# A change to a kernel

A Trainium2 kernel in Tile. Each change is traced through the code before it is run; then its result is given, and at the end why.

## The inputs

From the reference program:

~~~python
D_MODEL = 1024
BATCH = 1
SEQ = 512
DEPTH = 2
GRID_W = 64
CTX_LEN = 256
NORM_EPS = 1e-6
HEAD_DIM = 64
DIFF_HEADS = 4
DIFF_VDIM = 2 * HEAD_DIM
DIFF_WIDTH = DIFF_HEADS * DIFF_VDIM
DIFF_PROJ = 3 * DIFF_WIDTH
DIFF_SUBLN_EPS = 1e-5
Q_BLOCK = 128
ROPE_BASE = 10000.0
ROPE_AXIS_DIM = HEAD_DIM // 2
RWKV_HEADS = 8
RWKV_WIDTH = RWKV_HEADS * HEAD_DIM
DECAY_LORA = 64
ICLR_LORA = 64
GATE_LORA = 128
RWKV_PROJ = 3 * RWKV_WIDTH + DECAY_LORA + ICLR_LORA + GATE_LORA
RWKV_SPLITS = (RWKV_WIDTH, 2 * RWKV_WIDTH, 3 * RWKV_WIDTH, 3 * RWKV_WIDTH + DECAY_LORA, 3 * RWKV_WIDTH + DECAY_LORA + ICLR_LORA)
RWKV_GN_EPS = 64e-5
EVEN_PROJ = DIFF_PROJ + RWKV_PROJ
MIX_WIDTH = DIFF_WIDTH + RWKV_WIDTH
SSM_INNER = 2 * D_MODEL
SSM_HEAD_DIM = 64
SSM_HEADS = SSM_INNER // SSM_HEAD_DIM
SSM_GROUPS = 4
SSM_HEADS_PER_GROUP = SSM_HEADS // SSM_GROUPS
SSM_STATE = 128
SSM_CONV = 5
SSM_CHUNK = 128
SSM_CONV_CH = SSM_INNER + 2 * SSM_GROUPS * SSM_STATE
SSM_NORM_EPS = 1e-5
~~~

The reference program's inputs, by name, type and shape:

~~~text
x: float32 [1, 512, 1024]
c: float32 [1, 1024]
ctx: float32 [1, 256, 1024]
c_ctx: float32 [1024]
ada_w: float32 [2, 1024, 6144]
ada_b: float32 [2, 6144]
norm_mix: float32 [2, 1024]
norm_ffn: float32 [2, 1024]
ev_w_in: float32 [1, 1024, 3328]
ev_w_out: float32 [1, 1024, 1024]
diff_lambda: float32 [1, 4, 64]
diff_subln: float32 [1, 128]
rwkv_mu: float32 [1, 2, 1792]
rwkv_w0: float32 [1, 2, 512]
rwkv_w_up: float32 [1, 2, 64, 512]
rwkv_a0: float32 [1, 2, 512]
rwkv_a_up: float32 [1, 2, 64, 512]
rwkv_g_up: float32 [1, 128, 512]
rwkv_k_k: float32 [1, 512]
rwkv_k_a: float32 [1, 512]
rwkv_r_k: float32 [1, 8, 64]
rwkv_ln_w: float32 [1, 512]
rwkv_ln_b: float32 [1, 512]
ssm_w_in: float32 [1, 1024, 5184]
ssm_conv_w: float32 [1, 5, 3072]
ssm_conv_b: float32 [1, 3072]
ssm_dt_bias: float32 [1, 2, 32]
ssm_a_log: float32 [1, 2, 32]
ssm_d: float32 [1, 32]
ssm_norm_w: float32 [1, 2048]
ssm_w_out: float32 [1, 2048, 1024]
ffn_w_up: float32 [2, 1024, 5632]
ffn_conv_w: float32 [2, 3, 2816]
ffn_conv_b: float32 [2, 2816]
ffn_w_down: float32 [2, 2816, 1024]
final_norm: float32 [1024]
~~~

## The kernel

This version passes the check below. Parts that the changes do not touch are left out, as marked.

~~~python
import math
from contextlib import ExitStack
import numpy as np
import concourse.bass as bass
from concourse import mybir
F32 = mybir.dt.float32
F32R = mybir.dt.float32r
BF16 = mybir.dt.bfloat16
AF = mybir.ActivationFunctionType
ALU = mybir.AluOpType
AX = mybir.AxisListType
PSUM = bass.MemoryType.PSUM
DRAM = bass.MemoryType.DRAM
D = 1024
KD = 8
NCTX = 256
NLAT = 512
T = 768
# ... lines 19 to 21 left out
NH = 22
EPS = 1e-6
# ... lines 24 to 45 left out
def shape_constants():
# ... lines 47 to 58 left out
    tok = np.arange(NLAT)
# ... lines 60 to 65 left out
    put("rs", sign * np.sin(ang.astype(np.float64)))
    return c
def host_layout(inp):
# ... lines 69 to 75 left out
    for name, key in (
        ("ada_b", "ada_b"), ("norm_mix", "norm_mix"), ("norm_ffn", "norm_ffn"), ("final_norm", "final_norm"),
        ("mu", "rwkv_mu"), ("w0", "rwkv_w0"), ("a0", "rwkv_a0"), ("k_k", "rwkv_k_k"), ("k_a", "rwkv_k_a"),
# ... lines 79 to 88 left out
    cT = np.ascontiguousarray(np.stack([f["c"][0], f["c_ctx"]], axis=-1).reshape(KD, 128, 2).transpose(1, 0, 2))
    lora = np.concatenate([f["rwkv_w_up"][0], f["rwkv_a_up"][0]], axis=1).transpose(1, 0, 2)
    return {
        "xT": xT, "cT": cT, "par": par, "lamv": np.broadcast_to(f["diff_lambda"].reshape(1, 256), (128, 256)).copy(), "cst": shape_constants(),
        "ada_w": f["ada_w"], "ev_w_in": f["ev_w_in"][0], "ev_w_out": f["ev_w_out"][0],
        "lora": np.ascontiguousarray(lora), "g_up": f["rwkv_g_up"][0],
# ... lines 95 to 102 stand in the diff
    if dump is None:
        def dump(name, ap):
            return None
    def act(o, i, func, bias=0.0, scale=1.0, **kw):
        S.activation(out=o, in_=i, func=func, bias=bias, scale=scale, **kw)
    def tt(o, x, y, op):
        V.tensor_tensor(out=o, in0=x, in1=y, op=op)
    def ts(o, x, s1, op0, s2=None, op1=None):
        if op1 is None:
            V.tensor_scalar(out=o, in0=x, scalar1=s1, scalar2=None, op0=op0)
        else:
            V.tensor_scalar(out=o, in0=x, scalar1=s1, scalar2=s2, op0=op0, op1=op1)
    def stt(o, x, s, y, op0, op1):
        V.scalar_tensor_tensor(out=o, in0=x, scalar=s, in1=y, op0=op0, op1=op1)
    def split(hi, lo, src):
        act(hi, src, AF.Copy)
        tt(lo, src, hi.bitcast(F32), ALU.subtract)
    HALF = ((0, slice(0, 64), slice(64, 128)), (1, slice(64, 128), slice(0, 64)))
    MUL, ADD, SUB, MAX, MIN = ALU.mult, ALU.add, ALU.subtract, ALU.max, ALU.min
    with ExitStack() as es:
        cp = es.enter_context(tc.tile_pool(name="cp", bufs=1))
        wp = es.enter_context(tc.tile_pool(name="wp", bufs=2))
        pd = None
        wsp = None
        dr = es.enter_context(tc.tile_pool(name="dr", bufs=1, space=DRAM))
        par = cp.tile([128, NPAR], F32, name="par")
        cst = cp.tile([128, NCST - 1024], F32, name="cst")
        SY.dma_start(out=par, in_=a["par"])
        SY.dma_start(out=cst, in_=a["cst"][:, 0:NCST - 1024])
        def P(name, i=0, n=1):
            o, w = PCOLS[name]
            return par[:, o + i:o + i + n]
# ... lines 135 to 141 left out
        ones = small[:, 0:1]
        mod = cp.tile([128, 2, 48, 2], F32, name="mod")
        am = cp.tile([128, 2, 2, 8, 2], F32, name="am")
# ... lines 145 to 147 left out
        SY.dma_start(out=ct, in_=a["cT"])
        act(cs[:, :, 0:2], ct, AF.Silu)
        def wload(src, k, m):
            w = wsp.tile([128, 8, 128], F32, tag="ws", name="ws", bufs=3)
            SY.dma_start(out=w[:, 0:k, 0:m], in_=src.rearrange("(k p) m -> p k m", p=128))
            return w[:, 0:k, 0:m]
        def wsplit(src, k):
            w = wload(src, k, 128)
            hi = wsp.tile([128, 8, 128], F32R, tag="wh", name="wh")[:, 0:k, :]
            lo = wsp.tile([128, 8, 128], F32R, tag="wl", name="wl")[:, 0:k, :]
            split(hi, lo, w)
            return hi, lo
        def mm3(ps, whl, xhl, k0, nk, segs, first=True, last=True, xk0=0):
            wh, wl = whl
            xh, xl = xhl
            for k in range(nk):
                for j, (w, x) in enumerate(((wh, xh), (wh, xl), (wl, xh))):
                    for po, lo, hi in segs:
                        PE.matmul(ps[:, po:po + hi - lo], lhsT=w[:, k0 + k, :], rhs=x[:, xk0 + k, lo:hi],
                                  start=(first and k == 0 and j == 0), stop=(last and k == nk - 1 and j == 2))
        def mm3k(blocks, xhl, nk):
            xh, xl = xhl
            for k in range(nk) if isinstance(nk, int) else nk:
                for whl, dsts in blocks:
                    for j, (w, x) in enumerate(((whl[0], xh), (whl[0], xl), (whl[1], xh))):
                        for o, lo, hi in dsts:
                            PE.matmul(o, lhsT=w[:, k, :], rhs=x[:, k, lo:hi], start=(k == 0 and j == 0),
                                      stop=(k == KD - 1 and j == 2))
        DSEG = ((256, 0, NCTX), (512, NCTX, T))
        LSEG = ((512, 0, NLAT),)
        LSEG_OFF = ((512, NCTX, T),)
        def dense_ps():
            return pd.tile([128, 1024], F32, tag="d", name="dps")
        def ada_out(ps, layer, b0):
# ... lines 182 to 184 left out
            tt(mod[:, layer, b0:b0 + 4, :],
               ps[:, 128:256].rearrange("p (g c) -> p g c", g=4)[:, :, 0:2],
               P("ada_b", layer * 48 + b0, 4).unsqueeze(2).to_broadcast([128, 4, 2]), ADD)
        def ada(layer, blocks, psf, pool):
            for b0 in blocks:
                ps = psf()
                src = a["ada_w"][layer][:, b0 * 128:(b0 + 4) * 128].rearrange("(k p) m -> p k m", p=128)
                for k0 in range(0, KD, 2):
                    w = pool.tile([128, 2, 512], F32, tag="aws", name="aws", bufs=8)
                    SY.dma_start(out=w, in_=src[:, k0:k0 + 2, :])
                    for k in range(2):
                        for g in range(4):
                            PE.matmul(ps[32 * g:32 * g + 32, 0:128], lhsT=cs[:, k0 + k, :], rhs=w[:, k, g * 128:(g + 1) * 128],
                                      start=(k0 + k == 0), stop=(k0 + k == KD - 1))
                ada_out(ps, layer, b0)
        def prep_am(layer, which, pname, k0=0, n=8):
            b0 = 8 + 24 * which + k0
            stt(am[:, layer, which, k0:k0 + n], mod[:, layer, b0:b0 + n, :], 1.0,
                P(pname, layer * 8 + k0, n).unsqueeze(2).to_broadcast([128, n, 2]), ADD, MUL)
        def rsqrt_small(v, n, pool=None):
# ... lines 205 to 210 left out
            ts(t, t, -0.5, MUL, 1.5, ADD)
            tt(r, r, t, MUL)
            return r
        def bcast_rows(ps, off, r, nt):
            for i in range(nt):
                PE.matmul(ps[:, off + i * 128:off + (i + 1) * 128], lhsT=r[:, i:i + 1].to_broadcast([128, 128]),
                          rhs=ident, start=True, stop=True)
        def bcast_heads(ps, off, r, nt):
            for i in range(nt):
                for e in range(2):
                    PE.matmul(ps[64 * e:64 * e + 64, off + i * 128:off + (i + 1) * 128],
                              lhsT=r[:, 2 * i + e:2 * i + e + 1].to_broadcast([128, 64]), rhs=ident, start=True, stop=True)
        def norm_rows(x, sqf, n, nk, col, scale, eps, ps=None, pool=None):
            nt = n // 128
            if ps is None:
                ps = dense_ps()
            for k in range(nk):
                sq = sqf(k)
                act(sq, x(k), AF.Square)
                for i in range(nt):
                    PE.matmul(ps[:, 16 * i:16 * i + 1], lhsT=sq[:, i * 128:(i + 1) * 128], rhs=col,
                              start=(k == 0 and i == 0), stop=(k == nk - 1 and i == nt - 1))
            v = (pool or wp).tile([128, 48], F32, tag="rsv", name="rsv", bufs=2)[:, 0:nt]
            ts(v, ps[:, 0:16 * nt].rearrange("p (i c) -> p i c", c=16)[:, :, 0], scale, MUL, eps, ADD)
            r = rsqrt_small(v, nt, pool)
# ... lines 236 to 273 stand in the diff
        gd = dr.tile([128, 4, T], F32, name="gd")
        rwd = dr.tile([128, 4, T], F32, name="rwd")
        ePO, PO = ExitStack(), []
        def outw(m, k0):
# ... lines 278 to 285 stand in the diff
            pr0 = e0.enter_context(tc.tile_pool(name="pr0", bufs=1))
            wa = pr0.tile([128, 2, T], F32, name="wa")
            G.memset(wa, 0.0)
            lora = pr0.tile([128, 2, 512], F32, name="lora")
            with ExitStack() as e1:
                pd = e1.enter_context(tc.tile_pool(name="pd", bufs=2, space=PSUM))
                wsp = e1.enter_context(tc.tile_pool(name="wsp", bufs=2))
                p0 = e1.enter_context(tc.tile_pool(name="p0", bufs=1))
                pp = e1.enter_context(tc.tile_pool(name="pp", bufs=2, space=PSUM))
                hh = p0.tile([128, KD, T], F32R, name="hh")
# ... lines 296 to 313 stand in the diff
                    SY.dma_start(out=lora, in_=a["lora"])
                    first_ps = [dense_ps(), dense_ps()]
                    mm3k([(w, [(ps[:, po:po + hi - lo], lo, hi) for po, lo, hi in DSEG]) for w, ps in zip(first_w, first_ps)],
                         (hh, hl), KD)
                    first_ps = dict(zip((8, 4), first_ps))
                dump("mod0", mod[:, 0, 0:16, :])
                dump("h0", hh.bitcast(F32))
                dump("h0l", hl.bitcast(F32))
                if stop == "h0":
                    return
                hs = (hh, hl)
                p0 = e1.enter_context(tc.tile_pool(name="p0b", bufs=1))
                rot = p0.tile([128, 1024], F32, name="rot")
                SY.dma_start(out=rot, in_=a["cst"][:, NCST - 1024:NCST])
# ... lines 328 to 330 left out
                SY.dma_start(out=lsrc[:, 0:256], in_=a["lamv"])
# ... lines 332 to 336 left out
                tt(lam[:, 4:5], lam[:, 3:4], lam[:, 2:3], SUB)
                lam_init = 0.8 - 0.6 * math.exp(0.0)
                ts(lam[:, 5:6], lam[:, 4:5], -lam_init, ADD)
                nlam = lam[:, 5:6]
                subw = p0.tile([128, 1], F32, name="subw")
                ts(subw, P("subln"), 1.0 - lam_init, MUL)
                def proj0(m, base):
                    if base == 0 and m in first_ps:
                        return first_ps.pop(m)
                    ps = dense_ps()
                    w = wsplit(a["ev_w_in"][:, base + m * 128:base + (m + 1) * 128], KD)
                    mm3(ps, w, hs, 0, KD, DSEG)
                    return ps
                def rope(ps, nm):
                    o = p0.tile([128, T], F32, tag=nm, name=nm, bufs=2)
                    act(o[:, 0:NCTX], ps[:, 256:512], AF.Copy)
                    sh = p0.tile([128, NLAT], F32, tag="rsh", name="rsh", bufs=1)
                    V.stream_shuffle(sh, ps[:, 512:1024], [(i + 16) % 32 for i in range(32)])
                    tt(o[:, NCTX:T], ps[:, 512:1024], rot[:, 0:512], MUL)
                    tt(sh, sh, rot[:, 512:1024], MUL)
                    tt(o[:, NCTX:T], o[:, NCTX:T], sh, ADD)
                    return o
                def tr_evac(src_cols, hi, lo):
                    n = len(src_cols)
                    ps = pp.tile([128, 512], F32, tag="t", name="tps", bufs=1)
# ... lines 362 to 380 left out
                def softmax_units(qs, ks, q0, nq, nk, vbase, aTh, aTl):
# ... lines 382 to 385 left out
                    for m, own, oth in HALF:
                        off = m * nk
# ... lines 388 to 408 left out
                def attention(h, qs, ks, vT):
# ... lines 410 to 414 left out
                    for q0, nqt, nk, o0 in ((0, 2, 256, 0), (256, 4, T, 256)):
# ... lines 416 to 419 left out
                        po = pp.tile([128, 512], F32, tag="t", name="tps", bufs=1)
# ... lines 421 to 426 left out
                    rs = norm_rows(lambda k: ot, lambda k: p0.tile([128, T], F32, tag="sqa", name="sqa", bufs=1),
                                   T, 1, ones, 1.0 / 128, 1e-5, ps=pp.tile([128, 1536], F32, tag="s", name="s", bufs=1)[:, 0:1024])
# ... lines 429 to 456 left out
                for j in (4, 5, 6, 7, 0, 1, 2, 3, 8, 9, 10, 11):
# ... lines 458 to 464 left out
                    if j == 7:
                        ps = pp.tile([128, 1536], F32, tag="s", name="s", bufs=1)
                        for m, kr in enumerate(krs):
                            sq = p0.tile([128, T], F32, tag="sqa", name="sqa", bufs=1)
# ... lines 469 to 495 left out
            with ExitStack() as e2:
                pw = e2.enter_context(tc.tile_pool(name="pw", bufs=1))
# ... lines 498 to 500 left out
                ZB, EB, AB, CA = 12, 1, 3, 10
# ... lines 502 to 537 left out
                first = {}
# ... lines 539 to 624 left out
                def invert(mt):
# ... lines 626 to 644 left out
                    for st_ in range(2):
                        for u2 in range(2):
# ... lines 647 to 657 left out
                            for i in range(2):
                                dst, src = (dt_[B1[i], us, :], mp[B1[i]]) if st_ == 0 else (mt[B0[i], us, 32:64], mp[B0[i]])
# ... lines 660 to 766 left out
                def finish(tq, q, n_):
                    xps = (gps, fps)[n_ % 2]
                    y = yts[tq // 256 * 256][:, :, tq % 256:tq % 256 + 128]
                    yc = xps()
                    for m in range(4):
                        PE.matmul(yc[:, m, :], lhsT=cen, rhs=y[:, m, :], start=True, stop=True)
                    sq = pw.tile([128, 4, 128], F32, tag="kb", name="sq", bufs=ZB)
                    act(sq, yc, AF.Square)
                    tt(y, yc, q[:, :, 1, :], MUL)
                    ps = xps()
                    for m in range(4):
                        PE.matmul(ps[:, 0, 2 * m:2 * m + 2], lhsT=sq[:, m, :], rhs=bd[:, ::64], start=(m == 0), stop=(m == 3))
                    v = wp.tile([128, 48], F32, tag="rsv", name="rsv", bufs=2)[:, 0:8]
                    ts(v, ps[:, 0, 0:8], 1.0 / 64, MUL, 64e-5, ADD)
                    r = rsqrt_small(v, 8)
                    ps = xps()
                    bcast_heads(ps.rearrange("p m t -> p (m t)"), 0, r, 4)
                    tt(y, y, ps, MUL)
                    tt(y, y, q[:, :, 0, :], ADD)
                    SY.dma_start(out=rwd[:, :, tq:tq + 128], in_=y)
# ... lines 787 to 804 left out
                def ada_gen():
                    loads = [(layer, b0, k0) for layer, lo in ((0, 16), (1, 0)) for b0 in range(lo, 48, 4) for k0 in range(0, KD, 2)]
                    ws = {}
                    def load(i):
                        if i < len(loads):
                            layer, b0, k0 = loads[i]
                            src = a["ada_w"][layer][:, b0 * 128:(b0 + 4) * 128].rearrange("(k p) m -> p k m", p=128)
# ... lines 812 to 831 left out
                def att_part(ath, atl, m):
                    wh, wl = outw(m, 0)
# ... lines 834 to 848 left out
                for gi in range(3):
# ... lines 850 to 859 left out
                    for c in range(4):
# ... lines 861 to 868 left out
                        if gi == 2:
                            done = {0: (0, 128), 1: (), 2: (512, 384), 3: (640, 256)}[c]
                            for tq in done:
                                finish(tq, finish_pre(tq), tq // 128)
# ... lines 873 to 875 left out
                        if gi == 1 and c == 3:
# ... lines 877 to 880 left out
                            po = ePO.enter_context(tc.tile_pool(name="po", bufs=1, side="right"))
                            PO.append(po)
                            ath = po.tile([128, 4, T], F32R, name="ath")
                            atl = po.tile([128, 4, T], F32R, name="atl")
                            for k in range(4):
                                f = po.tile([128, T], F32, tag="xp", name="xp", bufs=2)
                                SY.dma_start(out=f, in_=attd[:, k, :])
                                split(ath[:, k, :], atl[:, k, :], f)
                        if gi == 2:
                            att_part(ath, atl, 2 * c)
                            att_part(ath, atl, 2 * c + 1)
                    cks, mt = nxt, nmt
                if stop == "rwkv":
                    dump("rw", rwd)
                    dump("mod", mod)
                    return
# ... lines 897 to 921 stand in the diff
                    cw = [P("ffn_cw", layer * 66 + i * 22 + j) for i in range(3)]
                    act(t, ps[:, off:1024], AF.Identity, bias=P("ffn_cb", layer * 22 + j), scale=cw[1])
                    for c, lo, hi in segs:
                        stt(t[:, lo + 1:hi], ps[:, off + lo:off + hi - 1], cw[0], t[:, lo + 1:hi], MUL, ADD)
                        stt(t[:, lo:hi - 1], ps[:, off + lo + 1:off + hi], cw[2], t[:, lo:hi - 1], MUL, ADD)
# ... lines 927 to 945 stand in the diff
            split(dst[0][:, k, :], dst[1][:, k, :], f)
# ... lines 947 to 953 stand in the diff
                mix = (pm.tile([128, 4, T], F32R, name="mh"), pm.tile([128, 4, T], F32R, name="ml"))
                for k in range(4):
# ... lines 956 to 978 stand in the diff
            pxl = es.enter_context(tc.tile_pool(name="pxl", bufs=1, side="right"))
            xl = pxl.tile([128, KD, NLAT], F32, name="xl")
            for m in range(KD):
                G.tensor_copy(out=xl[:, m, :], in_=x[:, m, NCTX:T])
            with ExitStack() as e:
                pd = e.enter_context(tc.tile_pool(name="pd3", bufs=2, space=PSUM))
                ps_ = e.enter_context(tc.tile_pool(name="ps3", bufs=4, space=PSUM))
                wsp = e.enter_context(tc.tile_pool(name="wsp3", bufs=2, side="right"))
                ph = e.enter_context(tc.tile_pool(name="ph", bufs=1, side="right"))
                h1 = (ph.tile([128, KD, T], F32R, name="h1h"), ph.tile([128, KD, T], F32R, name="h1l"))
                ch = ph.tile([128, NLAT], F32R, name="ch")
                eh = ph.tile([128, NLAT], F32R, name="eh")
# ... lines 991 to 997 left out
                for d, nm in ((0, "triu"), (1, "tril")):
                    ts(mneg[:, d], C(nm), 2.0 ** 100, MUL, -2.0 ** 100, ADD)
# ... lines 1000 to 1002 left out
                ts(cwh, P("conv_w", 0, 120), 0.5, MUL)
                ts(cbh, P("conv_b", 0, 24), 0.5, MUL)
                pa = e.enter_context(tc.tile_pool(name="pa", bufs=1, side="right"))
                WIN = a["ssm_w_in"]
                def sps():
                    return ps_.tile([128, 512], F32, tag="s", name="sps")
                def wsplit_g(w):
                    hi = wsp.tile([128, 8, 128], F32R, tag="wh", name="wh", bufs=2)
                    lo = wsp.tile([128, 8, 128], F32R, tag="wl", name="wl", bufs=2)
# ... lines 1012 to 1014 left out
                    G.tensor_tensor(out=lo, in0=w, in1=hi.bitcast(F32), op=SUB)
                    return hi, lo
                def wload_g(src, k, m):
                    w = wsp.tile([128, 8, 128], F32, tag="ws", name="ws", bufs=2)
                    w = w.rearrange("p k m -> p (k m)")[:, 0:k * m].rearrange("p (k m) -> p k m", m=m)
                    SY.dma_start(out=w, in_=src.rearrange("(k p) m -> p k m", p=128))
                    return w
                XS = ((256, 0, NCTX), (512, NCTX, T))
                def conv_silu(ps, segs, ci, cv, o):
                    for off, n in segs:
                        o_ = 0 if off == segs[0][0] else segs[0][1]
                        v = cv[:, o_:o_ + n]
                        act(v, ps[:, off:off + n], AF.Identity, bias=cbh[:, ci:ci + 1], scale=cwh[:, 48 + ci:49 + ci])
                        for i in (0, 1, 3, 4):
                            s_ = i - 2
                            a0, a1 = max(0, -s_), n - max(0, s_)
                            stt(v[:, a0:a1], ps[:, off + a0 + s_:off + a1 + s_], cwh[:, i * 24 + ci:i * 24 + ci + 1], v[:, a0:a1], MUL, ADD)
                    act(o, cv, AF.Tanh)
                    stt(o, o, 1.0, cv, ADD, MUL)
                XF, SZ, BF, CF, GY, GN = {}, {}, {}, {}, {}, {}
                def cv_tile():
                    return pa.tile([128, T], F32, tag="cv", name="cv", bufs=1)
                def item_x(j):
# ... lines 1038 to 1040 left out
                    return dict(src=WIN[:, 2048 + j * 128:2176 + j * 128], k=KD, m=128, evac=evac, dst="dense", seg=XS)
                def item_b(g):
# ... lines 1043 to 1045 left out
                    return dict(src=WIN[:, 4096 + g * 128:4224 + g * 128], k=KD, m=128, evac=evac, dst="dense", seg=XS)
                def item_c(g):
                    def evac(ps):
                        CF[g] = pa.tile([128, NLAT], F32, tag="cf", name="cf", bufs=2)
                        conv_silu(ps, ((512, 512),), 20 + g, cv_tile()[:, 0:NLAT], CF[g])
                    return dict(src=WIN[:, 4608 + g * 128:4736 + g * 128], k=KD, m=128, evac=evac, dst="dense", seg=((512, NCTX, T),))
                def item_z(j):
                    def evac(ps):
                        SZ[j] = pa.tile([128, NLAT], F32, tag="sz", name="sz", bufs=2)
                        act(SZ[j], ps[:, 512:1024], AF.Tanh, scale=0.5)
                        stt(SZ[j], SZ[j], 1.0, ps[:, 512:1024], ADD, MUL)
                    return dict(src=WIN[:, j * 128:(j + 1) * 128], k=KD, m=128, evac=evac, dst="dense", seg=((512, NCTX, T),))
                def item_o(g, m0):
# ... lines 1059 to 1068 stand in the diff
                        gh, gl = GN[it["out"]]
                        for k in range(4):
                            for j, (w, x) in enumerate(((wh, gh), (wh, gl), (wl, gh))):
                                PE.matmul(ps[:, 512 * h:512 * h + 512], lhsT=w[:, k, h * 128:(h + 1) * 128], rhs=x[k],
                                          start=(k == 0 and j == 0), stop=(k == 3 and j == 2))
                        return
                    xh, xlo = h1
                    for k in range(4 * h, 4 * h + 4):
                        for j, (w, x) in enumerate(((wh, xh), (wh, xlo), (wl, xh))):
                            for po, lo, hi in it["seg"]:
                                PE.matmul(ps[:, po:po + hi - lo], lhsT=w[:, k, :], rhs=x[:, k, lo:hi],
                                          start=(k == 0 and j == 0), stop=(k == KD - 1 and j == 2))
                def load_item(it):
                    if it is not None and "raw" not in it and "w" not in it:
                        it["raw"] = wload_g(it["src"], it["k"], it["m"])
                def split_item(it):
                    if it is not None and "w" not in it:
                        load_item(it)
                        it["w"] = wsplit_g(it["raw"])
                def dense_stream(items):
                    prev = None
                    for n, it in enumerate(items):
                        nxt = items[n + 1] if n + 1 < len(items) else None
                        nx2 = items[n + 2] if n + 2 < len(items) else None
                        split_item(it)
                        load_item(nxt)
                        ps = dense_ps()
                        mm_half(it, ps, 0)
                        if prev is not None:
                            prev[0]["evac"](prev[1])
                        yield
                        split_item(nxt)
                        load_item(nx2)
                        mm_half(it, ps, 1)
                        prev = (it, ps)
                        yield
                    prev[0]["evac"](prev[1])
                def dt_chain(pt, psd):
                    n = T // 2
                    def tl(nm):
                        return pt.tile([128, n], F32, name=nm)
# ... lines 1110 to 1114 left out
                    act(na, P("a_log"), AF.Exp)
                    ts(na, na, -1.0, MUL)
# ... lines 1117 to 1194 left out
                def scan(u):
# ... lines 1196 to 1265 left out
                    def ex_act(h, pss):
                        exs = []
                        for d in range(2):
                            ix = d * 32 + h0 + h
                            x_ = pb.tile([128, 512], F32, tag="ex", name="ex", bufs=2)
# ... lines 1271 to 1275 left out
                    def m_of(exs):
                        m_ = pb.tile([128, 512], F32, tag="m_", name="m_", bufs=3)
# ... lines 1278 to 1332 left out
                    m0 = m_of(x0)
# ... lines 1334 to 1342 left out
                    d0 = yd_mm(0, (m0, m1))
# ... lines 1344 to 1357 left out
                    if jj == 1:
                        psn = sps()
                        for x4 in range(4):
                            sq = pb.tile([128, 512], F32, tag="t%d" % (x4 % 2), name="t")
                            act(sq, GY[4 * g + x4], AF.Square)
                            for i in range(4):
                                PE.matmul(psn[:, 16 * i:16 * i + 1], lhsT=sq[:, i * 128:(i + 1) * 128], rhs=ones,
# ... lines 1365 to 1367 left out
                        ts(v, psn[:, 0:64].rearrange("p (i c) -> p i c", c=16)[:, :, 0], 1.0 / 512, MUL, 1e-5, ADD)
                        r_ = rsqrt_small(v, 4)
                        psb = sps()
                        bcast_rows(psb, 0, r_, 4)
                        yield
                        his, los = [], []
                        for x4 in range(4):
                            j = 4 * g + x4
                            gv = GY[j]
                            gl = pb.tile([128, 512], F32R, tag="gl", name="gl", bufs=4)
                            gh = pb.tile([128, 512], F32R, tag="gh", name="gh", bufs=4)
                            stt(gv, gv, P("norm_w", j), psb, MUL, MUL)
                            act(gh, gv, AF.Copy)
                            tt(gl, gv, gh.bitcast(F32), SUB)
# ... lines 1382 to 1388 stand in the diff
                with tc.tile_pool(name="pn", bufs=1, side="right") as pn:
                    wdt = pn.tile([128, 8, 192], F32, name="wdt")
                    wd = [pn.tile([128, 8, 192], F32R, name="wd%d" % i) for i in range(2)]
                    G.memset(wdt[:, :, 0:64], 0.0)
# ... lines 1393 to 1409 stand in the diff
                    g, jj = divmod(u, 2)
                    its = []
                    if u > 0:
                        its += [item_z(2 * u), item_z(2 * u + 1)]
                    if u < 7:
# ... lines 1415 to 1417 left out
                    if g > 0 and jj == 0 and g < 3:
                        its += [item_o(g - 1, m0) for m0 in range(0, KD, 2)]
                    if u == 7:
                        its += [item_o(2, m0) for m0 in range(0, KD, 2)]
                    units.append(its)
                counts = [2 * len(its) for its in units]
                dg_ = dense_stream(pre + [it for its in units for it in its])
                with tc.tile_pool(name="pt", bufs=1) as pt:
                    dtg = dt_chain(pt, psd)
                    next(dtg)
                    first_items[0]["evac"](psx[0])
                    next(dtg)
                    first_items[1]["evac"](psx[1])
# ... lines 1431 to 1438 left out
                    for _ in range(3):
                        next(dg_)
                pb_ = e.enter_context(tc.tile_pool(name="pb", bufs=1, side="right"))
                PT["pb"] = pb_
                for u in range(8):
# ... lines 1444 to 1451 left out
                            done += 1
                        if i < n - 1:
                            next(dg_, None)
                    for _ in sg_:
                        pass
# ... lines 1457 to 1466 stand in the diff
            dump("xa1", xl)
        with ExitStack() as e:
# ... lines 1469 to 1488 stand in the diff
    import concourse.tile as _tile
    from concourse.bass_utils import run_bass_kernel_spmd as _run
    arrays = {f"in_{k}": v for k, v in host_layout(inputs).items()}
    nc = _bacc.Bacc("TRN2", target_bir_lowering=False, num_devices=1)
    aps = {k[3:]: nc.dram_tensor(k, v.shape, mybir.dt.from_np(v.dtype), kind="ExternalInput").ap() for k, v in arrays.items()}
# ... lines 1494 to 1498 left out
    return np.ascontiguousarray(o.transpose(2, 1, 0)).reshape(1, NLAT, D)
~~~

## The check

Each version is built for the chip and then run in the instruction-level simulator with its race detector on. The run must end, and the outputs must be finite and agree with the reference within bounds. A version can fail by a data race, a semaphore race, a deadlock, NaN or inf, wrong values, a read of memory that it has not written, or a refusal by the build. The simulator fills memory that was never written with NaN and refuses most reads of bytes that still belong to an earlier tile. Tile gives a tile its slot at its first write; tiles of one tag take their slots in the order in which the code first writes them, while other ready work may be reordered; a deadlock over slots is found when the kernel is built.

## Change 1, to the kernel above

~~~diff
--- before.py
+++ after.py
@@ -95,8 +95,9 @@
         "ssm_w_in": f["ssm_w_in"][0], "ssm_w_out": f["ssm_w_out"][0],
         "ffn_w_up": f["ffn_w_up"], "ffn_w_down": f["ffn_w_down"],
     }
-SEG_ALL = ((1, 0, NCTX), (0, NCTX, T))
+SEG_ALL = ((0, NCTX, T), (1, 0, NCTX))
 SEG_LAT = ((0, 0, NLAT),)
+SEG_HALF = ((0, 0, 256), (0, 256, 512))
 def build(tc, a, out, dump=None, stop=None):
     nc = tc.nc
     V, S, G, PE, SY = nc.vector, nc.scalar, nc.gpsimd, nc.tensor, nc.sync
@@ -236,38 +237,37 @@
             bcast_rows(ps, 1024 - n, r, nt)
             return ps[:, 1024 - n:1024]
         class SqSum:
-            def __init__(self, pool, n):
-                self.pool, self.n, self.k = pool, n, 0
-                self.acc = pool.tile([128, n], F32, tag="nacc", name="nacc", bufs=1)
+            def __init__(self, pool, lo, hi, nm=""):
+                self.pool, self.lo, self.hi, self.nm, self.first = pool, lo, hi, nm, True
+                self.acc = pool.tile([128, hi - lo], F32, tag="nacc" + nm, name="nacc", bufs=1)
             def add(self, xk):
-                if self.k == 0:
+                xk = xk[:, self.lo:self.hi]
+                if self.first:
                     act(self.acc, xk, AF.Square)
                 else:
-                    sq = self.pool.tile([128, self.n], F32, tag="nsq", name="nsq", bufs=2)
+                    sq = self.pool.tile([128, self.hi - self.lo], F32, tag="nsq" + self.nm, name="nsq", bufs=2)
                     act(sq, xk, AF.Square)
                     tt(self.acc, self.acc, sq, ADD)
-                self.k += 1
-            def finish(self, ps=None):
-                nt = self.n // 128
-                if ps is None:
-                    ps = dense_ps()
+                self.first = False
+            def finish(self, sums, rows):
+                nt = (self.hi - self.lo) // 128
                 for i in range(nt):
-                    PE.matmul(ps[:, 16 * i:16 * i + 1], lhsT=self.acc[:, i * 128:(i + 1) * 128], rhs=ones,
+                    PE.matmul(sums[:, 16 * i:16 * i + 1], lhsT=self.acc[:, i * 128:(i + 1) * 128], rhs=ones,
                               start=(i == 0), stop=(i == nt - 1))
                 v = wp.tile([128, 48], F32, tag="rsv", name="rsv", bufs=2)[:, 0:nt]
-                ts(v, ps[:, 0:16 * nt].rearrange("p (i c) -> p i c", c=16)[:, :, 0], 1.0 / D, MUL, EPS, ADD)
+                ts(v, sums[:, 0:16 * nt].rearrange("p (i c) -> p i c", c=16)[:, :, 0], 1.0 / D, MUL, EPS, ADD)
                 r = rsqrt_small(v, nt)
-                bcast_rows(ps, 1024 - self.n, r, nt)
-                return ps[:, 1024 - self.n:1024]
-        def modulate(pool, x, h, rs, layer, which, segs, n, ks=range(KD)):
+                bcast_rows(rows, 0, r, nt)
+                return rows
+        def modulate(pool, x, h, rs, r0, layer, which, segs, ks=range(KD)):
             hh, hl = h
             for k in ks:
-                u = pool.tile([128, n], F32, tag="nu", name="nu", bufs=2)
                 for c, lo, hi in segs:
+                    u = pool.tile([128, 512], F32, tag="nu", name="nu", bufs=3)[:, 0:hi - lo]
                     b = mod[:, layer, 24 * which + k, c:c + 1]
-                    stt(u[:, lo:hi], x[:, k, lo:hi], am[:, layer, which, k, c:c + 1], rs[:, lo:hi], MUL, MUL)
-                    act(hh[:, k, lo:hi], u[:, lo:hi], AF.Identity, bias=b)
-                    stt(hl[:, k, lo:hi], u[:, lo:hi], b, hh[:, k, lo:hi].bitcast(F32), ADD, SUB)
+                    stt(u, x[:, k, lo:hi], am[:, layer, which, k, c:c + 1], rs[:, lo - r0:hi - r0], MUL, MUL)
+                    act(hh[:, k, lo:hi], u, AF.Identity, bias=b)
+                    stt(hl[:, k, lo:hi], u, b, hh[:, k, lo:hi].bitcast(F32), ADD, SUB)
         projd = dr.tile([4, 128, 4, T], F32, name="projd")
         attd = dr.tile([128, 4, T], F32, name="attd")
         xd = dr.tile([128, KD, T], F32, name="xd")
@@ -278,8 +278,8 @@
             src = a["ev_w_out"][k0 * 128:(k0 + 4) * 128, m * 128:(m + 1) * 128]
             w = PO[0].tile([128, 4, 128], F32, tag="ow", name="ow", bufs=2)
             SY.dma_start(out=w, in_=src.rearrange("(k p) m -> p k m", p=128))
-            hi = PO[0].tile([128, 4, 128], F32R, tag="oh", name="oh", bufs=2)
-            lo = PO[0].tile([128, 4, 128], F32R, tag="ol", name="ol", bufs=2)
+            hi = PO[0].tile([128, 4, 128], F32R, tag="oh", name="oh", bufs=4)
+            lo = PO[0].tile([128, 4, 128], F32R, tag="ol", name="ol", bufs=4)
             split(hi, lo, w)
             return hi, lo
         with ExitStack() as e0:
@@ -296,18 +296,19 @@
                 hl = p0.tile([128, KD, T], F32R, name="hl")
                 with tc.tile_pool(name="px", bufs=1) as px:
                     x = px.tile([128, KD, T], F32, name="x")
-                    nsq = SqSum(px, T)
+                    nsq = SqSum(px, 0, T)
                     for k in range(KD):
                         SY.dma_start(out=x[:, k, :], in_=a["xT"][:, k, :])
                         nsq.add(x[:, k, :])
-                    rs = nsq.finish(pp.tile([128, 1536], F32, tag="s", name="s", bufs=1)[:, 0:1024])
+                    rs = pp.tile([128, 1536], F32, tag="s", name="s", bufs=1)
+                    rs = nsq.finish(rs[:, 0:256], rs[:, 512:1280])
                     def t_ps():
                         return pp.tile([128, 512], F32, tag="t", name="tps", bufs=1)
                     first_w = []
                     for k0 in (0, 4):
                         ada(0, (k0, 8 + k0), t_ps, px)
                         prep_am(0, 0, "norm_mix", k0, 4)
-                        modulate(px, x, (hh, hl), rs, 0, 0, SEG_ALL, T, range(k0, k0 + 4))
+                        modulate(px, x, (hh, hl), rs, 0, 0, 0, SEG_ALL, range(k0, k0 + 4))
                         if k0 == 0:
                             for m in (8, 4):
                                 first_w.append(wsplit(a["ev_w_in"][:, m * 128:(m + 1) * 128], KD))
@@ -897,25 +898,38 @@
         def residual(x, ps, layer, gidx, m, segs, off):
             for c, lo, hi in segs:
                 stt(x[:, m, lo:hi], ps[:, off + lo:off + hi], mod[:, layer, gidx * 8 + m, c:c + 1], x[:, m, lo:hi], MUL, ADD)
-        def ffn(layer, x, nsq, segs, n, msegs, pool, after):
+        def norm_start(pool, norms, x, hs, layer, which, banks, segs, blocks):
+            for sn, seg, sums, rows in zip(norms, segs, (banks[1][:, 256:320], banks[1][:, 320:352]),
+                                           (banks[0][:, 0:segs[0][2] - segs[0][1]], banks[1][:, 0:256])):
+                rs = sn.finish(sums, rows)
+                modulate(pool, x, hs, rs, seg[1], layer, which, (seg,))
+                for k in range(KD):
+                    for f in blocks:
+                        f(k, seg[1], seg[2])
+        def dense_block(whl, hs, ps, off):
+            def f(k, lo, hi):
+                for j, (w, x) in enumerate(((whl[0], hs[0]), (whl[0], hs[1]), (whl[1], hs[0]))):
+                    PE.matmul(ps[:, off + lo:off + hi], lhsT=w[:, k, :], rhs=x[:, k, lo:hi],
+                              start=(k == 0 and j == 0), stop=(k == KD - 1 and j == 2))
+            return f
+        def ffn(layer, x, norms, segs, nsegs, n, msegs, pool, after):
             off = 1024 - n
             hs = (pool.tile([128, KD, n], F32R, name="fhh"), pool.tile([128, KD, n], F32R, name="fhl"))
             up = a["ffn_w_up"][layer]
             dn = a["ffn_w_down"][layer]
             def upw(col):
                 return wsplit(up[:, col * 128:(col + 1) * 128], KD)
-            def dests(ps):
-                return [(ps[:, po:po + hi - lo], lo, hi) for po, lo, hi in msegs]
             def up1(col):
                 ps = dense_ps()
-                mm3k([(upw(col), dests(ps))], hs, KD)
+                mm3(ps, upw(col), hs, 0, KD, msegs)
                 return ps
             w0, w1 = upw(NH), upw(0)
-            modulate(pool, x, hs, nsq.finish(), layer, 1, segs, n)
             ps0, ps1 = dense_ps(), dense_ps()
-            mm3k([(w0, dests(ps0)), (w1, dests(ps1))], hs, KD)
+            rsp = dense_ps()
+            norm_start(pool, norms, x, hs, layer, 1, (rsp[:, 512:1024], rsp[:, 0:512]), nsegs, [dense_block(w0, hs, ps0, off), dense_block(w1, hs, ps1, off)])
             for j0, j1 in ((0, 8), (8, 16), (16, 22)):
                 acts = []
+                nk = j1 - j0
                 for j in range(j0, j1):
                     ps = up1(NH + j) if j else ps0
                     t = pool.tile([128, n], F32, tag="fg", name="fg", bufs=2)
@@ -927,19 +941,40 @@
                     act(t, t, AF.Silu)
                     ps = up1(j) if j else ps1
                     tt(t, t, ps[:, off:1024], MUL)
-                    ah = pool.tile([128, n], F32R, tag="ah", name="ah", bufs=12)
-                    al = pool.tile([128, n], F32R, tag="al", name="al", bufs=12)
+                    ah = pool.tile([128, T], F32R, tag="ah", name="ah", bufs=12)[:, 0:n]
+                    al = pool.tile([128, T], F32R, tag="al", name="al", bufs=12)[:, 0:n]
                     split(ah, al, t)
                     acts.append((ah, al))
+                def down(ps, whl, lo, hi):
+                    for k, (ah, al) in enumerate(acts):
+                        for j, (w, x_) in enumerate(((whl[0], ah), (whl[0], al), (whl[1], ah))):
+                            PE.matmul(ps[:, off + lo:off + hi], lhsT=w[:, k, :], rhs=x_[:, lo:hi],
+                                      start=(k == 0 and j == 0), stop=(k == nk - 1 and j == 2))
+                held = []
                 for m in range(KD):
-                    ps = dense_ps()
-                    wh, wl = wsplit(dn[j0 * 128:j1 * 128, m * 128:(m + 1) * 128], j1 - j0)
-                    for k, (ah, al) in enumerate(acts):
-                        mm3(ps, (wh[:, k:k + 1], wl[:, k:k + 1]), (ah.unsqueeze(1), al.unsqueeze(1)), 0, 1, msegs,
-                            first=(k == 0), last=(k == j1 - j0 - 1))
-                    residual(x, ps, layer, 5, m, segs, off)
-                    if j1 == NH:
-                        after(m)
+                    src = dn[j0 * 128:j1 * 128, m * 128:(m + 1) * 128]
+                    if j1 < NH:
+                        ps = dense_ps()
+                        mm3d = wsplit(src, nk)
+                        for k, (ah, al) in enumerate(acts):
+                            mm3(ps, (mm3d[0][:, k:k + 1], mm3d[1][:, k:k + 1]), (ah.unsqueeze(1), al.unsqueeze(1)), 0, 1, msegs,
+                                first=(k == 0), last=(k == nk - 1))
+                        residual(x, ps, layer, 5, m, segs, off)
+                        continue
+                    w = wload(src, nk, 128)
+                    whl = [pool.tile([128, T], F32R, tag=tg, name="wd", bufs=12).rearrange("p (k m) -> p k m", m=128) for tg in ("ah", "al")]
+                    split(whl[0], whl[1], w)
+                    held.append((m, whl))
+                    todo = [(m, whl, nsegs[0])]
+                    if m < 4:
+                        todo.append((m, whl, nsegs[1]))
+                    if m == KD - 1:
+                        todo += [(m_, w_, nsegs[1]) for m_, w_ in held[4:]]
+                    for m_, w_, seg in todo:
+                        ps = dense_ps()
+                        down(ps, w_, seg[1], seg[2])
+                        residual(x, ps, layer, 5, m_, (seg,), off)
+                        after(m_, nsegs.index(seg))
         def load_split(pool, dst, k, src, n):
             f = pool.tile([128, n], F32, tag="lsp", name="lsp", bufs=3)
             SY.dma_start(out=f, in_=src)
@@ -947,7 +982,7 @@
         with ExitStack() as e3:
             pxr = e3.enter_context(tc.tile_pool(name="pxr", bufs=1))
             x = pxr.tile([128, KD, T], F32, name="x0")
-            nsq = SqSum(pxr, T)
+            nsq = [SqSum(pxr, lo, hi, "ab"[i]) for i, (c, lo, hi) in enumerate(SEG_ALL)]
             with ExitStack() as e:
                 pd = e.enter_context(tc.tile_pool(name="pd1", bufs=3, space=PSUM))
                 pm = e.enter_context(tc.tile_pool(name="pm", bufs=1))
@@ -956,23 +991,33 @@
                     load_split(pm, mix, k, rwd[:, k, :], T)
                 for m in range(KD):
                     SY.dma_start(out=x[:, m, :], in_=xd[:, m, :])
+                held = []
                 for m in range(KD):
-                    ps = dense_ps()
-                    mm3(ps, outw(m, 4), mix, 0, 4, DSEG)
-                    residual(x, ps, 0, 2, m, SEG_ALL, 256)
-                    nsq.add(x[:, m, :])
+                    whl = outw(m, 4)
+                    held.append((m, whl))
+                    todo = [(m, whl, 0)]
+                    if m < 4:
+                        todo.append((m, whl, 1))
+                    if m == KD - 1:
+                        todo += [(m_, w_, 1) for m_, w_ in held[4:]]
+                    for m_, w_, si in todo:
+                        c, lo, hi = SEG_ALL[si]
+                        ps = dense_ps()
+                        mm3(ps, w_, mix, 0, 4, ((256 + lo, lo, hi),))
+                        residual(x, ps, 0, 2, m_, (SEG_ALL[si],), 256)
+                        nsq[si].add(x[:, m_, :])
             ePO.close()
             dump("xa0", x)
             nsq1 = []
-            def after0(m):
-                if m == 0:
-                    nsq1.append(SqSum(pxr, T))
-                nsq1[0].add(x[:, m, :])
+            def after0(m, si):
+                if not nsq1:
+                    nsq1.extend(SqSum(pxr, lo, hi, "ab"[i]) for i, (c, lo, hi) in enumerate(SEG_ALL))
+                nsq1[si].add(x[:, m, :])
             with ExitStack() as e:
                 pd = e.enter_context(tc.tile_pool(name="pd2", bufs=4, space=PSUM))
                 wsp = e.enter_context(tc.tile_pool(name="wsp2", bufs=2))
                 pf = e.enter_context(tc.tile_pool(name="pf", bufs=1))
-                ffn(0, x, nsq, SEG_ALL, T, DSEG, pf, after0)
+                ffn(0, x, nsq, SEG_ALL, SEG_ALL, T, DSEG, pf, after0)
             dump("xb0", x)
             if stop == "l0":
                 return
@@ -1059,10 +1104,7 @@
                     def evac(ps):
                         for i in range(2):
                             residual(xl, ps, 1, 2, m0 + i, SEG_LAT, 512 * i)
-                        after1(m0)
                     return dict(src=a["ssm_w_out"][g * 512:(g + 1) * 512, m0 * 128:(m0 + 2) * 128], k=4, m=256, evac=evac, out=g)
-                def after1(m0):
-                    return None
                 def mm_half(it, ps, h):
                     wh, wl = it["w"]
                     if "out" in it:
@@ -1382,7 +1424,6 @@
                             his.append(gh)
                             los.append(gl)
                         GN[g] = (his, los)
-                rs = nsq1[0].finish()
                 first_items = [item_x(0), item_x(1)]
                 for it in first_items:
                     split_item(it)
@@ -1393,17 +1434,17 @@
                     G.memset(wdt[:, :, 128:192], 0.0)
                     SY.dma_start(out=wdt[:, :, 64:128], in_=WIN[:, SSM_IN - 64:SSM_IN].rearrange("(k p) m -> p k m", p=128))
                     split(wd[0], wd[1], wdt)
-                    modulate(pn, x, h1, rs, 1, 0, SEG_ALL, T)
                     psd = sps()
                     psx = [dense_ps(), dense_ps()]
+                    blocks = [dense_block(it["w"], h1, ps, 256) for it, ps in zip(first_items, psx)]
+                    norm_start(pn, nsq1, x, h1, 1, 0, (sps(), sps()), SEG_ALL, blocks)
                     for k in range(KD):
                         for j, (wi, xi) in enumerate(((0, 0), (0, 1), (1, 0))):
                             for hf in range(2):
                                 PE.matmul(psd[:, 0:384], lhsT=wd[wi][:, k, 64 - 64 * hf:192 - 64 * hf], rhs=h1[xi][:, k, 384 * hf:384 * hf + 384],
                                           start=(k == 0 and j == 0 and hf == 0), stop=(k == KD - 1 and j == 2 and hf == 1))
-                        for it, ps in zip(first_items, psx):
-                            mm3k([(it["w"], [(ps[:, po:po + hi - lo], lo, hi) for po, lo, hi in XS])], h1, (k,))
                 e3.close()
+                pnq = es.enter_context(tc.tile_pool(name="pnq", bufs=1))
                 pre = [item_z(0), item_z(1), item_b(0), item_c(0)]
                 units = []
                 for u in range(8):
@@ -1457,10 +1498,24 @@
                 for _ in dg_:
                     pass
                 dump("gyl", xl)
-                nsq2 = []
+                nsq2 = [SqSum(pnq, lo, hi, "ab"[i]) for i, (c, lo, hi) in enumerate(SEG_HALF)]
+                def o_part(it, m0, si):
+                    wh, wl = it["w"]
+                    gh, gl = GN[3]
+                    ps = dense_ps()
+                    lo, hi = (0, NLAT) if si is None else SEG_HALF[si][1:]
+                    for i in range(2):
+                        for k in range(4):
+                            for j, (w, x_) in enumerate(((wh, gh), (wh, gl), (wl, gh))):
+                                PE.matmul(ps[:, 512 * i + lo:512 * i + hi], lhsT=w[:, k, i * 128:(i + 1) * 128], rhs=x_[k][:, lo:hi],
+                                          start=(k == 0 and j == 0), stop=(k == 3 and j == 2))
+                        for sj in ((0, 1) if si is None else (si,)):
+                            residual(xl, ps, 1, 2, m0 + i, (SEG_HALF[sj],), 512 * i)
+                            nsq2[sj].add(xl[:, m0 + i, :])
                 tail_items = [item_o(3, m0) for m0 in range(0, KD, 2)]
-                for _ in dense_stream(tail_items):
-                    pass
+                for it, m0, si in ((0, 0, None), (1, 2, None), (2, 4, 0), (3, 6, 0), (2, 4, 1), (3, 6, 1)):
+                    split_item(tail_items[it])
+                    o_part(tail_items[it], m0, si)
             if stop == "mamba":
                 dump("xa1", xl)
                 return
@@ -1469,20 +1524,20 @@
             pd = e.enter_context(tc.tile_pool(name="pd5", bufs=4, space=PSUM))
             wsp = e.enter_context(tc.tile_pool(name="wsp5", bufs=2))
             pf = e.enter_context(tc.tile_pool(name="pf1", bufs=1))
-            nsq = SqSum(pf, NLAT)
-            for m in range(KD):
-                nsq.add(xl[:, m, :])
             nsq3 = []
-            def after3(m):
-                if m == 0:
-                    nsq3.append(SqSum(pf, NLAT))
-                nsq3[0].add(xl[:, m, :])
-            ffn(1, xl, nsq, SEG_LAT, NLAT, LSEG, pf, after3)
-            rs = nsq3[0].finish()
-            for k in range(KD):
-                o = pf.tile([128, NLAT], F32, tag="nu", name="nu", bufs=2)
-                stt(o, xl[:, k, :], P("final_norm", k), rs, MUL, MUL)
-                SY.dma_start(out=out[:, k, :], in_=o)
+            def after3(m, si):
+                if not nsq3:
+                    nsq3.extend(SqSum(pnq, lo, hi, "ab"[i]) for i, (c, lo, hi) in enumerate(SEG_HALF))
+                nsq3[si].add(xl[:, m, :])
+            ffn(1, xl, nsq2, SEG_LAT, SEG_HALF, NLAT, LSEG, pf, after3)
+            ps = dense_ps()
+            for si, (c, lo, hi) in enumerate(SEG_HALF):
+                rs = nsq3[si].finish(ps[:, 256 + 64 * si:320 + 64 * si], ps[:, 512:768] if si == 0 else ps[:, 0:256])
+                for k in range(0, KD, 2):
+                    o = pf.tile([128, 2, 256], F32, tag="nu", name="nu", bufs=3)
+                    for i in range(2):
+                        stt(o[:, i, :], xl[:, k + i, lo:hi], P("final_norm", k + i), rs, MUL, MUL)
+                    SY.dma_start(out=out[:, k:k + 2, lo:hi], in_=o)
 _OUT = (128, KD, NLAT)
 def kernel(**inputs):
     import concourse.bacc as _bacc
~~~

### Trace

1. The diff in order.
- `SEG_ALL` is reversed to latents first. `SEG_HALF` is new.
- `SqSum` takes `lo, hi, nm`. Its tags become `nacc`/`nsq` plus a suffix, and `finish(sums, rows)` writes two given PSUM ranges.
- `modulate` allocates `nu` as [128,512], bufs 3, per segment, and indexes `rs` from `r0`.
- `outw`: `oh`, `ol` go from 2 to 4 slots.
- First norm: sums go in cols 0:256 and rows in cols 512:1280 of the three-bank `s` tile.
- `norm_start` and `dense_block` are new. `ffn` uses them, changes `up1` to `mm3`, widens `ah`/`al` to T, and keeps the last down weights in those tags.
- e3: the output projection and residual run per segment, with `held`.
- Layer 1 start: `norm_start` on two `sps` tiles. Pool `pnq` opens after `e3.close()`.
- Tail: `o_part` replaces `dense_stream(tail_items)`.
- Final norm: halves, with paired output DMAs.

2. First norm. nt = 6, so sums use cols 0..80. `bcast_rows(rows, 0, r, 6)` writes 512..1279 in blocks of 128. Block 3 ends at 1024 and block 4 starts there, so no matmul crosses a bank. `modulate` with r0 = 0 reads `rs[:, 256:768]`, which is PSUM cols 768:1280, over banks 1 and 2. Is a two-bank VectorE read legal? The Trainium skill's advanced details page says trn2 allows reading several PSUM banks with one instruction. The `stt` has one PSUM input, and `x` and the scalar are in SBUF. `nu` costs 3 × 2048 B, against 2 × 3072 B before, so it is equal.

3. `norm_start` in layer 0. `banks = (rsp[:, 512:1024], rsp[:, 0:512])`. Segment (0,256,768): sums in rsp 256:320 (nt 4, 64 columns), rows in rsp 512:1024. Segment (1,0,256): sums 320:352 (nt 2, 32 columns), rows 0:256. `rs[:, lo - r0:hi - r0]` gives 0:512 and 0:256, which match. The second sums matmul has start and clears bits in rsp's low bank. The PSUM page of the Trainium skill says only bits are cleared, not data. The first sums group is complete by then, and its `ts` read is ordered through the tile's bank-level dependencies.

4. `dense_block` with off 256. Segment 0 writes `ps[:, 512:1024]` and segment 1 writes 256:512. These are different banks, each with start at k=0,j=0 and stop at k=7,j=2. In layer 1, off = 512 and the halves land in 512:768 and 768:1024, the same bank. Do two open groups clash? `norm_start` runs all eight k of the first half for both blocks before the second half starts, so the groups do not overlap. The late start leaves the finished data alone.

5. Slots of `pd2`: `ps0`, `ps1`, `rsp` of 4 two-bank slots. `rsp` is written first and is free after the last `modulate` read. `w0`, `w1` fill `wh`/`wl` (2 slots) until the blocks end. The next `upw(1)` waits for the blocks only, which do not depend on it.

6. `up1` through `mm3`: DSEG groups sit in separate banks, and LSEG is one group. The products are the same as with `mm3k`.

7. Last down group: j0 = 16, nk = 6. The `wd` tile is [128,768] seen as (6,128), which equals `wload(src, 6, 128)`. Tags `ah`, `al` have 12 slots. Six acts stay live to the end. For m = 0..3 both segments run at once, so those weights retire; `held` keeps only Python names, and a release depends on accessors. At m = 7 the live tiles are 6 + 4 = 10. Can m = 6 stall? In strict rotation it would be the 29th `ah` tile and want the slot of the 17th, a live act. Tile, however, takes slots from a free pool. Two are free even with all ten live, so no cycle forms.

8. Order of that group: m=0 gives seg0, seg1; m=4 gives seg0; m=7 gives seg0, then seg1 of 4,5,6,7. Each (m, seg) pair appears exactly once. `residual` reads `off+lo:off+hi`, the columns `down` wrote in its own tile. `after0` makes both sums at the first call, and each sees eight adds. `nacca`/`naccb` are reused with one slot; the earlier pair was last read in `finish`, before this.

9. e3: `mm3` with `((256 + lo, lo, hi),)` writes 512:1024 or 256:512, and `residual` with off 256 reads the same columns. `oh`/`ol` at m=7 hold m=4..7, exactly four slots. No fifth is asked for, so there is no wait on itself.

10. Layer 1 start. `ps_` has four one-bank slots: two norm banks plus `psd`, and `pd3` two of two. Eight banks in all. `dense_block(..., 256)` covers the XS ranges. `psd` reads `h1` after both segments are complete, for all k. `x` and `nsq1` live in `pxr`, and `e3.close()` comes after the last reader.

11. `pnq` opens on the left after `pxr` has left it, `pt` stacks above it and closes first, and the other printed SBUF pools of `e` are on the right. It holds 6 KiB: 2 × 1 for sums and 4 × 1 for squares.

12. `o_part`. For None, i=0 writes 0:512 and i=1 writes 512:1024; the residual of each is split in halves. For si = 1 a fresh `ps` gets 256:512 and 768:1024, exactly what is read. Items 2 and 3 hold both `wh` slots across four calls; `split_item` skips a cached `w`, so neither is reloaded. `GN[3]` holds four `gh` and four `gl` tiles, and four slots exist for each. Every m is added once to each half. Groups 0 to 2 were added to `xl` when `dg_` was drained, so `nsq2` squares complete values.

13. Layer 1 `ffn`: the conv still uses SEG_LAT over 512 columns, so its halo across col 256 is kept. `nsq3` reuses the `pnq` tags after `nsq2`'s `finish`.

14. Final norm: sums 256:320 and 320:384, rows 512:768 and 0:256, each inside one bank. `o` [128,2,256] is 2 KiB, the same as the `nu` slot. The DMA covers `out[:, k:k+2, lo:hi]` for k = 0,2,4,6 in both halves, so all of `out` is written.

15. Space. Layer 0 `ffn` is unchanged. Layer 1 grows by 24 KiB in `ah`/`al`, where `x0` is gone. Its printed large tiles are 72 + 32 + 16 KiB. `po` grows by 8 KiB beside `pw`, and the scan stage by 6 KiB; most tiles of both stages are left out, so those totals cannot be formed.

16. Weighing. No ordering, bit or index fault was found. The riskiest new access is the reuse of `ah`/`al` slots for `wd`, closed by `if m < 4:` retiring four weights, which leaves ten live of twelve. What remains is the unseen space beside `pw` and in the scan. The version is expected to pass.

Verdict before the run: it passes the check (chance of passing: 80 in 100).

### Result

The version passed the check.

## Why change 1 passed

A near version deadlocked:

~~~text
DeadlockException: Deadlock detected!
Tile oh_8748 (needed by I-8750, InstActivation from kernel.py::108) is waiting for a slot of tag 'oh' (without tag= or offset=, a tile's tag is its name) of pool 'po' (bufs=2); all of that tag's slots are held by oh_8702, oh_8725.
If the tiles on a line above must be live at the same time, raise bufs= for their tag or give some of them another tag.
  line 1550, in kernel: with _tile.TileContext(nc) as tc:
~~~

From that version to this one (the hunks that bear on the fault; 8 others are left out):

~~~diff
--- before.py
+++ after.py
@@ -279,6 +279,6 @@
             w = PO[0].tile([128, 4, 128], F32, tag="ow", name="ow", bufs=2)
             SY.dma_start(out=w, in_=src.rearrange("(k p) m -> p k m", p=128))
-            hi = PO[0].tile([128, 4, 128], F32R, tag="oh", name="oh", bufs=2)
-            lo = PO[0].tile([128, 4, 128], F32R, tag="ol", name="ol", bufs=2)
+            hi = PO[0].tile([128, 4, 128], F32R, tag="oh", name="oh", bufs=4)
+            lo = PO[0].tile([128, 4, 128], F32R, tag="ol", name="ol", bufs=4)
             split(hi, lo, w)
             return hi, lo
~~~

The easiest place to break was the split output projection. For m = 4 to 7 only segment 0 runs at once. The segment 1 calls come from `todo += [(m_, w_, 1) for m_, w_ in held[4:]]`, which is reached only at m = 7. The `oh` and `ol` tiles of m = 4, 5, 6 and 7 must therefore be live together, four of each.

For m = 0 to 3, `if m < 4:` runs both segments in the same trip. Those tiles have no later accessor and their slots come back. The passing version gives both tags `bufs=4`, exactly the need.

The near version had `bufs=2`. Its message says `oh_8748`, needed by an activation (the `act(hi, src, AF.Copy)` of `split`), waits while `oh_8702` and `oh_8725` hold both slots. Those are likely m = 6 waiting on m = 4 and m = 5. Their last readers are written after m = 7, and each first writes a new `dense_ps()` tile, whose tag takes its slots in code order, so they follow m = 7's segment 0, whose own weights come after m = 6, and the wait closes on itself.

The rule comes from the message: tiles that must be live at once need that many slots of their tag. The same holding pattern on `ah`/`al` needs six acts plus four weights, 10 of 12 slots. The 8 other hunks of the near diff are not shown, and the message names only the tag `oh`.

On a chip. No chip run of this version is shown, and a pass in the simulator leaves that open.

The trace in hindsight. The forecast was right. Step 9 decided it, with "exactly four slots". Step 16 ranked `ah`/`al` as the riskiest reuse, although that tag has two slots to spare and `oh`/`ol` have none.

Step 5 is false in "The next `upw(1)`": at j = 1 the loop first calls `up1(NH + j)`, so the next load is `upw(23)`. Its conclusion stands.

Step 7 rested on slots coming from a free pool. The pass agrees: the build found no cycle there. Step 15 rested on left-out tiles. The pass settles that the 8 KiB in `po` and the 6 KiB in `pnq` fit.

To carry over. When a loop is split so that some trips keep their weights for a later pass, count the tiles of each tag live at the last trip before the deferred readers run, and compare that with `bufs`, including for tags allocated inside a helper such as `outw`.
